# A change to a kernel

A Trainium2 kernel in raw Bass. Each change is traced through the code before it is run; then its result is given, and at the end why.

## The inputs

From the reference program:

~~~python
D_MODEL = 1024
BATCH = 1
SEQ = 256
DEPTH = 2
CHUNK = 64
N_META = 16
Q_BLOCK = 128
EPS = 1e-6
ROPE_THETA = 10000.0
RET_HEADS = 4
RET_QK_DIM = 128
RET_V_DIM = 128
RET_QK_W = RET_HEADS * RET_QK_DIM
RET_WIDTH = RET_HEADS * RET_V_DIM
MLA_HEADS = 4
MLA_NOPE = 128
MLA_ROPE = 64
MLA_V = 128
MLA_Q_RANK = 256
MLA_KV_RANK = 128
MLA_WIDTH = MLA_HEADS * MLA_V
MIX_WIDTH = RET_WIDTH + MLA_WIDTH
IN_SIZES = (RET_QK_W, RET_QK_W, RET_WIDTH, RET_WIDTH, MLA_Q_RANK, MLA_KV_RANK, MLA_ROPE)
D_IN = sum(IN_SIZES)
IN_SPLITS = tuple(int(s) for s in np.cumsum(IN_SIZES)[:-1])
D_FF = 3584
N_EXPERTS = 8
TOP_K = 2
N_DENSE = (DEPTH + 1) // 2
N_MOE = DEPTH // 2
kernel_name = "hybrid_retention_mla_moe_chunk_causal"
_drawn_inputs = setup_inputs
def setup_inputs(seed: int = 0) -> dict:
    key = jax.random.key(seed)
    ks = jax.random.split(key, 24)
    f32 = jnp.float32
    def nrm(k, shape, fan_in):
        return jax.random.normal(k, shape, f32) * (fan_in ** -0.5)
    def gain(k, shape):
        return 1.0 + 0.02 * jax.random.normal(k, shape, f32)
    return {
        "x": jax.random.normal(ks[0], (BATCH, SEQ, D_MODEL), f32),
        "meta_tokens": jax.random.normal(ks[1], (N_META, D_MODEL), f32),
        "attn_norm": gain(ks[2], (DEPTH, D_MODEL)),
        "w_in": nrm(ks[3], (DEPTH, D_MODEL, D_IN), D_MODEL),
        "q_norm": gain(ks[4], (DEPTH, MLA_Q_RANK)),
        "w_uq": nrm(ks[5], (DEPTH, MLA_Q_RANK, MLA_HEADS * (MLA_NOPE + MLA_ROPE)), MLA_Q_RANK),
        "kv_norm": gain(ks[6], (DEPTH, MLA_KV_RANK)),
        "w_ukv": nrm(ks[7], (DEPTH, MLA_KV_RANK, MLA_HEADS * (MLA_NOPE + MLA_V)), MLA_KV_RANK),
        "ret_out_gain": gain(ks[8], (DEPTH, RET_WIDTH)),
        "mla_out_gain": gain(ks[9], (DEPTH, MLA_WIDTH)),
        "w_out": nrm(ks[10], (DEPTH, MIX_WIDTH, D_MODEL), MIX_WIDTH),
        "ffn_norm": gain(ks[11], (DEPTH, D_MODEL)),
        "dense_w_gate": nrm(ks[12], (N_DENSE, D_MODEL, D_FF), D_MODEL),
        "dense_w_up": nrm(ks[13], (N_DENSE, D_MODEL, D_FF), D_MODEL),
        "dense_w_down": nrm(ks[14], (N_DENSE, D_FF, D_MODEL), D_FF),
        "router_w": nrm(ks[15], (N_MOE, D_MODEL, N_EXPERTS), D_MODEL),
        "moe_w_gate": nrm(ks[16], (N_MOE, N_EXPERTS, D_MODEL, D_FF), D_MODEL),
        "moe_w_up": nrm(ks[17], (N_MOE, N_EXPERTS, D_MODEL, D_FF), D_MODEL),
        "moe_w_down": nrm(ks[18], (N_MOE, N_EXPERTS, D_FF, D_MODEL), D_FF),
        "final_norm": gain(ks[19], (D_MODEL,)),
    }
def setup_inputs(seed=0):
    import zlib
    import numpy as np
    out = dict(_drawn_inputs(seed))
    spreads = {}
    factors = {'ret_out_gain': 4.641, 'final_norm': 8.163, 'q_norm': 3.572, 'ffn_norm': 3.396}
    for name, (base, spread) in spreads.items():
        noise = np.random.default_rng([zlib.crc32(name.encode()), seed]).standard_normal(out[name].shape)
        drawn = base * np.exp(spread * noise) if base else spread * noise
        out[name] = __import__('jax').numpy.asarray(drawn.astype(out[name].dtype))
    for name, factor in factors.items():
        out[name] = (out[name] * factor).astype(out[name].dtype)
    return out
~~~

## The kernel

This version passes the check below. Parts that the changes do not touch are left out, as marked.

~~~python
from contextlib import ExitStack
import numpy as np
import concourse.bass as bass
from concourse import mybir
F32 = mybir.dt.float32
F32R = mybir.dt.float32r
I32 = mybir.dt.int32
ALU = mybir.AluOpType
ACT = mybir.ActivationFunctionType
AX = mybir.AxisListType
P = 128
D = 1024
DK = D // P
META = 16
FRAMES = 256
# ... lines 16 to 18 left out
HEADS = 4
QR, KVR = 256, 128
ROPE = 64
SCALE = (P + ROPE) ** -0.5
DFF = 3584
EXPERTS = 8
# ... lines 25 to 30 stand in the diff
UNIT = 2048
SLOTS = 6
HSLOTS = 3
MOE_SLOTS = SLOTS + 2 * HSLOTS
UQ_COLS, UKV_COLS = 1536, 1024
DECAY, MASK = 384, 416
T1_COLS, T2_COLS = HEADS * DECAY + MASK, L
ATTN_UNITS = 18
CHUNKS = DFF // 256
FFN_UNITS = 3 * CHUNKS
DENSE_AT = ATTN_UNITS
ATTN1_AT = ATTN_UNITS + FFN_UNITS
MOE_AT = 2 * ATTN_UNITS + FFN_UNITS
FF_GROUPS = 4
FQ = DFF // (4 * FF_GROUPS)
FF_TILES = 4 * FQ // P
EXPERT_UNITS = FF_GROUPS * (DK + (FF_TILES + 1) // 2)
N_UNITS = MOE_AT + EXPERTS * EXPERT_UNITS
ROUNDS = -(-FRAMES // CAP)
PASSES = ROUNDS * EXPERTS
SLOT_COLS = PASSES + 1
# ... lines 52 to 56 left out
C_ID = 4 * L
C_TRI, C_IOTA = C_ID + P, C_ID + 2 * P
C_LOW = C_IOTA + P
C_ROW = C_LOW + EXPERTS * EXPERTS
# ... lines 61 to 86 left out
FFN_POS = {key: n for n, key in enumerate(FFN_ORDER)}
MOE_ORDER = moe_order()
MOE_POS = {key: m for m, key in enumerate(MOE_ORDER)}
def moe_cols(key):
    return 8 * FQ if key[0] == "w" else D * min(2, FF_TILES - 2 * key[2])
def is_direct(n):
    return (n - (ATTN1_AT if n >= ATTN1_AT else 0)) in DIRECT
PIECES = [(0, slice(j * 512, (j + 1) * 512), j, j == 3) for j in range(4)]
PIECES += [(1, slice(j * 1024, (j + 1) * 1024), 3, j == 1) for j in range(2)]
SPLIT_OF = {}
DIRECT_OF = {}
for _n in range(MOE_AT):
    _t = DIRECT_OF if is_direct(_n) else SPLIT_OF
    _t[_n] = len(_t)
MOE_SPLIT = len(SPLIT_OF)
UNIT_OF = {v: k for k, v in SPLIT_OF.items()}
def build(nc, stream, h0, gains, router_w, fnorm, consts, out):
    with ExitStack() as ctx:
        def sb(name, shape, dt=F32):
            return ctx.enter_context(nc.sbuf_tensor(name, shape, dt))
        def sem(name):
            return ctx.enter_context(nc.semaphore(name))
        ring_at = -(-nc.sbuf_base // 32) * 32
        ring = sb("ring", [P, SLOTS, UNIT])
        w_hi = sb("w_hi", [P, HSLOTS, UNIT], F32R)
        w_lo = sb("w_lo", [P, HSLOTS, UNIT], F32R)
        moe_ring = nc.alloc_sbuf_tensor_at("moe_ring", [P, MOE_SLOTS, UNIT], F32, offset=ring_at)
        hT = sb("hT", [P, DK, L])
        sq = sb("sq", [P, 8 * L])
        sq3 = sq[:, :].rearrange("p (k t) -> p k t", k=8)
        scratch = sb("scratch", [P, SCRATCH])
        parts = sb("parts", [P, 24 * L], F32R)
# ... lines 119 to 124 left out
        g_sb = sb("g_sb", [P, G_COLS])
        c_sb = sb("c_sb", [P, C_COLS])
        rw_sb = sb("rw_sb", [P, DK, EXPERTS])
        rw_gain = sb("rw_gain", [P, DK, EXPERTS])
        ones = sb("ones", [P, P])[:, :]
        warm = sb("warm", [P, 1])
        eps_sb = sb("eps_sb", [P, 1])
        nmx = sb("nmx", [P, HEADS, 3])
        sums = sb("sums", [P, HEADS, 3])
        rounds_sb = sb("rounds_sb", [P, 2], I32)
        r_row = sb("r_row", [P, L])
        cos_r, sin_r = sb("cos_r", [P, L]), sb("sin_r", [P, L])
        slot_sb = sb("slot_sb", [P, TILES_OF, SLOT_COLS, 3], I32)
        slot_gate = sb("slot_gate", [P, SLOT_COLS, TILES_OF])
        slot_norm = sb("slot_norm", [P, SLOT_COLS, TILES_OF])
# ... lines 140 to 145 stand in the diff
        hn_rows = nc.dram_tensor("hn_rows", (FRAMES, D), F32).ap()
        acc_rows = nc.dram_tensor("acc_rows", (FRAMES + CAP, D), F32).ap()
        slot_rows = nc.dram_tensor("slot_rows", (CAP * SLOT_COLS, 3), I32).ap()
        at = [0]
        def carve(n):
            a = scratch[:, at[0]:at[0] + n]
            at[0] += n
            assert at[0] <= SCRATCH, at[0]
            return a
        def carve3(a, b):
            return carve(a * b).rearrange("p (a b) -> p a b", a=a)
# ... lines 157 to 159 left out
        qpe, kpe, ckv, cq = carve3(2, L), carve(L), carve(L), carve3(2, L)
        raw = carve3(3, L)
        turned = rg[:, 0:3, :]
        rot = carve(L)
# ... lines 164 to 171 left out
        G = carve3(2, CAP)
        graded = carve(512)
        route = carve3(EXPERTS, 2)
        far = carve3(2, EXPERTS)
        logit, sel, gate = carve3(2, EXPERTS), carve3(2, EXPERTS), carve3(2, EXPERTS)
        cmp_a, cmp_b = carve3(2 * EXPERTS, EXPERTS), carve3(2 * EXPERTS, EXPERTS)
# ... lines 178 to 184 stand in the diff
        h_flat = hT[:, :, :].rearrange("p k t -> p (k t)")
        xt = h_flat[:, 0:TILES_OF * DK * TOK].rearrange("p (s c) -> p s c", s=TILES_OF)
        a_moe = h_flat[:, TILES_OF * DK * TOK:TILES_OF * (DK * TOK + FQ)].rearrange("p (s c) -> p s c", s=TILES_OF)
        ht = carve(FF_GROUPS * TILES_OF * FQ).rearrange("p (b s c) -> p b s c", b=FF_GROUPS, s=TILES_OF)
        assert at[0] <= GAIN_AT
        gain_row = scratch[:, GAIN_AT:GAIN_AT + D]
# ... lines 191 to 195 left out
        place = scratch[:, GAIN_AT + 2 * D:GAIN_AT + 2 * D + 2 * EXPERTS].rearrange("p (t e) -> p t e", t=2)
# ... lines 197 to 200 left out
        banks = ctx.enter_context(nc.psum_tensor("bank", [P, 8, 512], F32))
        bank = [banks[:, i, :] for i in range(8)]
        slot_in = [sem(f"slot_in{i}") for i in range(MOE_SLOTS)]
        direct_used, split_hi, split_lo, w_used = sem("direct_used"), sem("split_hi"), sem("split_lo"), sem("w_used")
# ... lines 205 to 220 left out
        sc_done, sc_free, p1_ready, exp_done, p2_ready = (
            sem("sc_done"), sem("sc_free"), sem("p1_ready"), sem("exp_done"), sem("p2_ready"))
        pt_done, pt_free, rs_done, decayed = sem("pt_done"), sem("pt_free"), sem("rs_done"), sem("decayed")
        silu_g, mix_ready, wo_done = sem("silu_g"), sem("mix_ready"), sem("wo_done")
        gu_done, silu_done, a_ready, d_done = sem("gu_done"), sem("silu_done"), sem("a_ready"), sem("d_done")
        link_sem = sem("vector_link")
# ... lines 227 to 233 stand in the diff
        g_ready, gt_done, xg_ready = sem("g_ready"), sem("gt_done"), sem("xg_ready")
        table_set, table_out, table_link, pair_set, slot_out, table_in = (
            sem("table_set"), sem("table_out"), sem("table_link"), sem("pair_set"), sem("slot_out"), sem("table_in"))
        ranked, gates_in = sem("ranked"), sem("gates_in")
        gates_ready, hn_out, rows_in, rows_set = sem("gates_ready"), sem("hn_out"), sem("rows_in"), sem("rows_set")
        acc_out, acc_in = sem("acc_out"), sem("acc_in")
# ... lines 240 to 244 left out
        def col(c, n=P):
            return c_sb[:, c:c + n]
        ident, tri = col(C_ID), col(C_TRI)
        def gain(c):
            return g_sb[:, c:c + 1]
        def slot(unit):
            return ring[:, unit % SLOTS, :]
        def moe_place(m):
            s = m % MOE_SLOTS
            if s < SLOTS:
                return s
            n = MOE_SPLIT - HSLOTS + (s - SLOTS) // 2
            return SLOTS + n % HSLOTS + HSLOTS * (s % 2)
        def moe_unit(m):
            return moe_ring[:, moe_place(m), 0:moe_cols(MOE_ORDER[m])]
        def moe_arrivals(m):
            return 16 * ((MOE_AT // SLOTS if m % MOE_SLOTS < SLOTS else 0) + m // MOE_SLOTS + 1)
        def arrived(eng, unit):
            eng.wait_ge(slot_in[unit % SLOTS], 16 * (unit // SLOTS + 1))
        def split(eng, unit):
            n = SPLIT_OF[unit]
            eng.wait_ge(split_lo, n + 1)
            return w_hi[:, n % HSLOTS, :], w_lo[:, n % HSLOTS, :]
# ... lines 268 to 285 left out
        def _(sp):
            def load(n, cols=UNIT):
                if n >= SLOTS:
                    old = n - SLOTS
                    if is_direct(old):
                        sp.wait_ge(direct_used, DIRECT_OF[old] + 1)
                    else:
                        sp.wait_ge(split_lo, SPLIT_OF[old] + 1)
                sp.dma_start(ring[:, n % SLOTS, 0:cols], stream[n, :, 0:cols]).then_inc(slot_in[n % SLOTS], 16)
            for u, c, i, end in PIECES:
                sp.dma_start(ring[:, u, c], stream[u, :, c]).then_inc(slot_in[u] if end else first_in[i], 16)
            load(2)
            load(3)
            sp.dma_start(c_sb[:, :], consts).then_inc(const_in, 16)
            sp.dma_start(rw_sb[:, :, :], router_w).then_inc(rw_in, 16)
            for n in range(4, MOE_AT):
                b = n - ATTN1_AT if n >= ATTN1_AT else n
                load(n, used_cols.get(b, UNIT) if b < ATTN_UNITS else UNIT)
# ... lines 304 to 330 stand in the diff
            sp.dma_start(out[0:P, :], res[:, 0, :]).then_inc(out_stored, 16)
            sp.wait_ge(res_ready, 2)
            sp.dma_start(out[P:2 * P, 0:512], res[:, 1, 0:512]).then_inc(out_stored, 16)
            sp.wait_ge(out_stored, 48)
        @block.gpsimd
        def _(pool):
# ... lines 337 to 343 left out
            g = g_sb[:, G_FFN + DK:G_FFN + 2 * DK].unsqueeze(2).to_broadcast([P, DK, EXPERTS])
            nc.gpsimd.tensor_tensor(rw_gain[:, :, :], rw_sb[:, :, :], g, ALU.mult).then_inc(rw_ready, 1)
            nc.gpsimd.iota(slot_sb[:, 0, :, 0:1], [[0, SLOT_COLS]], base=FRAMES, channel_multiplier=1).then_inc(table_set, 1)
# ... lines 347 to 351 left out
            pool.dma_start(slot_rows.rearrange("(c n) w -> c n w", c=CAP), slot_sb[0:CAP, 0, :, :]).then_inc(table_out, 16)
            pool.wait_ge(const_in, 16)
            pool.dma_start(acc_rows[FRAMES:FRAMES + CAP, :], c_sb[0:CAP, 0:D]).then_inc(acc_out, 16)
# ... lines 355 to 359 left out
            def step(ins):
                table_step[0] += 1
                ins.then_inc(table_link, 1)
                pool.wait_ge(table_link, table_step[0])
            def pick(dst, tmp, hot, values):
                step(nc.gpsimd.tensor_tensor(tmp, hot, values, ALU.mult))
                step(nc.gpsimd.tensor_tensor(tmp[:, :, 0:4], tmp[:, :, 0:4], tmp[:, :, 4:8], ALU.add))
                step(nc.gpsimd.tensor_tensor(tmp[:, :, 0:2], tmp[:, :, 0:2], tmp[:, :, 2:4], ALU.add))
                step(nc.gpsimd.tensor_tensor(dst, tmp[:, :, 0:1], tmp[:, :, 1:2], ALU.add))
            pool.wait_ge(ranked, 1)
            pick(v12[:, :, 0:1], gate, oh1, logit)
            pick(v12[:, :, 1:2], gate, oh2, logit)
            step(nc.gpsimd.tensor_tensor(v12[:, :, 2:3], v12[:, :, 1:2], v12[:, :, 0:1], ALU.subtract))
# ... lines 373 to 379 stand in the diff
            step(nc.gpsimd.tensor_scalar(slot_up2, slot_f, float(2 * CAP * SLOT_COLS), float(EXPERTS - CAP * SLOT_COLS), ALU.is_ge, ALU.mult))
            step(nc.gpsimd.tensor_tensor(slot_up, slot_f, slot_up, ALU.add))
            step(nc.gpsimd.tensor_tensor(slot_up, slot_up, slot_up2, ALU.add))
            step(nc.gpsimd.tensor_copy(tok_slot[:, :].rearrange("p (t i) -> p t i", t=2), slot_up))
            pair_gate = tok_pair[:, :, 1:2].bitcast(F32).rearrange("p (t i) n -> p t i n", t=2)
# ... lines 385 to 392 left out
            for n in range(4):
                pool.indirect_dma_start(
                    out=slot_rows, out_offset=bass.IndirectOffsetOnAxis(ap=tok_slot[:, n:n + 1], axis=0),
                    in_=tok_pair[:, n, :], in_offset=None).then_inc(slot_out, 16)
            pool.wait_ge(slot_out, 64)
            for q in range(4):
                pool.dma_start(slot_sb[TOK * q:TOK * (q + 1), :, :, :],
                               slot_rows.rearrange("(s t n) w -> t s n w", s=TILES_OF, t=TOK)).then_inc(table_in, 16)
            pool.wait_ge(table_in, 64)
            step(nc.gpsimd.tensor_copy(row_f[:, :, :].unsqueeze(3), slot_sb[:, :, :, 0:1]))
            step(nc.gpsimd.tensor_scalar(row_f[:, :, :], row_f[:, :, :], 4.0, col(C_QUARTER, 1), ALU.mult, ALU.add))
            step(nc.gpsimd.tensor_copy(row_of[:, :, :], row_f[:, :, :]))
            by_pass = slot_sb[:, :, :, :].rearrange("p s n w -> p n s w")
            nc.gpsimd.tensor_copy(slot_norm[:, 1:SLOT_COLS, :].unsqueeze(3), by_pass[:, 1:SLOT_COLS, :, 2:3].bitcast(F32)).then_inc(gates_ready, 1)
            nc.gpsimd.tensor_copy(slot_gate[:, :, :].unsqueeze(3), by_pass[:, :, :, 1:2].bitcast(F32)).then_inc(gates_ready, 1)
            step(nc.gpsimd.tensor_copy(slot_tok[:, :, 0, :].unsqueeze(3), by_pass[:, :, :, 0:1]))
            nc.gpsimd.tensor_scalar(slot_tok[:, :, 1, :], slot_tok[:, :, 0, :], float(P), None, ALU.subtract).then_inc(gates_ready, 1)
# ... lines 410 to 421 left out
            def rows_of(n):
                for s in range(TILES_OF):
                    pool.indirect_dma_start(
                        out=x_rows[:, s, :], out_offset=None, in_=hn_quarters,
                        in_offset=bass.IndirectOffsetOnAxis(ap=row_of[:, s, n:n + 1], axis=0),
                        bounds_check=4 * FRAMES - 1, oob_is_err=False).then_inc(rows_in, 16)
            def add_rows(n):
                for s in range(TILES_OF):
                    pool.wait_ge(ye_ready, TILES_OF * n + s + 1)
                    pool.indirect_dma_start(
                        out=acc_quarters, out_offset=bass.IndirectOffsetOnAxis(ap=row_of[:, s, n:n + 1], axis=0),
                        in_=ye[:, s, :], in_offset=None, compute_op=ALU.add).then_inc(acc_out, 16)
            def passes(first):
                for n in range(first, first + EXPERTS):
# ... lines 436 to 440 left out
            def take_back(count):
                pool.wait_ge(acc_out, 32 + 16 * TILES_OF * (count - 1))
                pool.dma_start(acc[:, :, :], acc_rows[0:FRAMES, :].rearrange("(t p) d -> p t d", t=2)).then_inc(acc_in, 16)
            passes(0)
            pool.wait_ge(rounds_ready, 1)
            rounds = pool.value_load(rounds_sb[0:1, 0:1], min_val=1, max_val=ROUNDS)
            with pool.If(rounds > 1):
                for r in range(1, ROUNDS):
                    passes(r * EXPERTS)
                take_back(PASSES)
            with pool.Else():
                take_back(EXPERTS)
# ... lines 453 to 466 stand in the diff
            def mm3(dst, sta, mov, start, stop, inc=None):
                mm(dst, sta[0], mov[0], start, False)
                mm(dst, sta[1], mov[0], False, False)
                mm(dst, sta[0], mov[1], False, stop, inc)
            def keep_clock(count, b=6):
                for _ in range(count):
                    mm(bank[b][:, 0:P], ones, ones, True, True)
            def square_sum(n):
                pe.wait_ge(sq_summed, n + 1)
                mm(norm_bank(n)[:, 0:L], ones, sq3[:, 3, :], True, True, ms_done)
            def attention(layer):
# ... lines 478 to 484 left out
                def proj(name, unit, half):
# ... lines 486 to 497 left out
                    if half:
                        used_up.append((w_used, 1))
                def proj_first(names):
# ... lines 501 to 505 left out
                    for k in range(DK):
                        if layer == 0 and k == DK - 2:
                            split(pe, u0)
                        elif layer == 0 and k % 2 == 0:
# ... lines 510 to 514 left out
                    used_up.append((w_used, 1))
                def ones_sum(name, srcs):
                    dst = rot_bank(name)
                    for i, x in enumerate(srcs):
                        mm(dst, ones, x, i == 0, i == len(srcs) - 1, out_done if i == len(srcs) - 1 else None)
                def up_q(name):
# ... lines 521 to 526 left out
                    for k in range(2):
                        mm(dst, w[:, k, tile * P:(tile + 1) * P], cq[:, k, f0:L], k == 0, k == 1, out_done if k else None)
# ... lines 529 to 661 left out
                def wo(d, heads, last):
                    w = [x.rearrange("p (k c) -> p k c", k=DK)[:, :, (d % 2) * P:(d % 2 + 1) * P]
                         for x in split(pe, u0 + U_WO + d // 2)]
                    for k in heads:
# ... lines 666 to 670 left out
                        inc = wo_done if last and k == 3 else mla_read if (d, k) == (DK - 1, DK - 1) else None
# ... lines 672 to 703 left out
            def logits(k0, k1):
# ... lines 705 to 707 left out
                for k in range(k0, k1):
                    pe.wait_ge(h_added, added + k + 1)
                    for t in range(2):
                        p0 = TILES[t][0]
                        mm(bank[6 + t][:, 0:EXPERTS], hT[:, k, p0:p0 + P], rw_gain[:, k, :],
# ... lines 713 to 720 left out
            def dense():
                def gate_up(c):
                    for j, kind in enumerate("gu"):
                        w = [x.rearrange("p (k c) -> p k c", k=DK) for x in split(pe, DENSE_AT + FFN_POS[kind, c])]
                        first = c == 0 and j == 0
# ... lines 726 to 729 left out
                        for k0, k1 in GROUPS if first else [(0, DK)]:
                            if first:
                                pe.wait_ge(row_ready, DK + k1)
                            for f in range(2):
                                for k in range(k0, k1):
                                    last = f == 1 and k == DK - 1
                                    mm3(bank[2 * j + f][:, 0:L], [x[:, k, f * P:(f + 1) * P] for x in w],
                                        row(1, k), k == 0, k == DK - 1, (gu_done if j else g_done) if last else None)
                        used_up.append((w_used, 1))
                        if first:
                            square_sum(1)
                def down(c):
# ... lines 742 to 751 left out
                    used_up.append((w_used, 1))
# ... lines 753 to 757 left out
            def routing():
# ... lines 759 to 761 left out
                mm(b[:, 0:8], tri, sel[:, 0, :], True, True)
                mm(b[:, 8:16], ones, sel[:, 0, :], True, False)
                mm(b[:, 8:16], tri, sel[:, 1, :], False, True, pos_done)
                mm(bank[3][:, 0:8], ones, sel[:, 0, :], True, False)
                mm(bank[3][:, 0:8], ones, sel[:, 1, :], False, True, total_done)
            def gather_first():
                pe.wait_ge(g_ready, 1)
                for half in range(2):
                    pe.wait_ge(gained_ready, 2 * half + 2)
                    for i in range(4):
                        for t in range(2):
                            d = 4 * half + i
# ... lines 774 to 790 stand in the diff
                                inc = None
                                if q == 3 and s == TILES_OF - 1:
                                    inc = w_used
# ... lines 794 to 819 stand in the diff
                        pe.wait_ge(ht_ready, it * (FF_GROUPS * TILES_OF) + TILES_OF * g + s + 1)
                        if s == TILES_OF - 1:
                            scatter_last(0)
                        for f in range(FF_TILES):
                            w = arrival(("d", g, f // 2)).rearrange("p (f n) -> p f n", n=D)
                            down_tile(g, f, s, w, y_tile if f == FF_TILES - 1 else None)
# ... lines 826 to 831 left out
                if last:
# ... lines 833 to 836 left out
            def scatter_last(s):
                pe.wait_ge(tokens_set, 1)
                pe.wait_ge(y_copied, s + 1)
                for half in range(2):
                    for t in range(2):
                        for q in (2 * half, 2 * half + 1):
                            r = slice(TOK * q, TOK * (q + 1))
# ... lines 844 to 848 left out
            pe.wait_ge(ones_set, 4)
            keep_clock(16)
            attention(0)
            dense()
            attention(1)
            keep_clock(5, 3)
# ... lines 855 to 864 stand in the diff
        @block.scalar
        def _(act):
            A = nc.scalar.activation
            def high(n):
                arrived(act, UNIT_OF[n])
                if n >= HSLOTS:
                    act.wait_ge(w_used, n - HSLOTS + 1)
                A(w_hi[:, n % HSLOTS, :], slot(UNIT_OF[n]), ACT.Copy).then_inc(split_hi, 1)
            def high_piece(piece):
                u, c, i, end = piece
                act.wait_ge(slot_in[u] if end else first_in[i], 16)
                A(w_hi[:, u, c], ring[:, u, c], ACT.Copy).then_inc(split_hi if end else first_hi, 1)
            def row_high(n, k):
                if n:
                    act.wait_ge(h_added, [0, 0, 8 + DK * (CHUNKS - 1)][n] + k + 1)
                elif k % 2 == 0:
# ... lines 881 to 889 left out
            def rows(n, late=(), mid=()):
                for k in range(DK):
# ... lines 892 to 899 left out
                    elif k == 6:
# ... lines 901 to 904 left out
            def attention(layer):
# ... lines 906 to 910 left out
                b = SPLIT_OF[base_of(layer)]
# ... lines 912 to 1054 left out
            def take_first(half):
                act.wait_ge(gt_done, half + 1)
                A(xt[:, :, half * P:(half + 1) * P].rearrange("p s (b t) -> p s b t", b=4),
                  bank[7 - half][:, 0:4 * CAP].rearrange("p (b s t) -> p s b t", b=4, s=TILES_OF), ACT.Copy).then_inc(xg_ready, 1 + half)
            def expert(it, final=False):
                A(norm_now[:, :], slot_norm[:, it, :], ACT.Copy).then_inc(norm_set, 1)
                act.wait_ge(norm_set, it + 1)
                for g in range(FF_GROUPS):
                    for s in range(TILES_OF):
                        if s < TILES_OF - 1:
                            act.wait_ge(e_gu, it * (FF_GROUPS * 2) + 2 * g + s + 1)
                        else:
                            act.wait_ge(w_used, it * EXPERT_UNITS + (MOE_SPLIT + MOE_POS["w", g, DK - 1] + 1))
                        if g:
                            act.wait_ge(e_af, it * (FF_GROUPS * TILES_OF) + TILES_OF * (g - 1) + s + 1)
                        A(sil_moe[:, s, :], bank[UP_BANKS[g][s]][:, 0:FQ], ACT.Silu, scale=norm_now[:, s:s + 1]).then_inc(e_silu, 1)
                if final:
                    return
                act.wait_ge(gates_ready, 3)
                act.wait_ge(acc_out, it * (16 * TILES_OF) + 32)
                for s in range(TILES_OF):
                    if s < TILES_OF - 1:
                        act.wait_ge(y_done, it * 2 + s + 1)
                    else:
                        act.wait_ge(w_used, it * EXPERT_UNITS + (MOE_SPLIT + EXPERT_UNITS))
                    A(ye[:, s, :], bank[DOWN_BANKS[s]][:, 0:256], ACT.Copy, scale=slot_gate[:, it, s:s + 1]).then_inc(ye_ready, 1)
                A(warm[:, :], eps_sb[:, :], ACT.Copy).then_inc(y_free, 1)
# ... lines 1082 to 1112 left out
            act.wait_ge(rounds_ready, 1)
            act.wait_ge(table_set, 5)
            last = act.value_load(rounds_sb[0:1, 1:2], min_val=EXPERTS - 1, max_val=PASSES - 1)
# ... lines 1116 to 1141 left out
        def _(dve):
            V = nc.vector
            chain = [0]
            def link(ins, inc=None):
                if inc is not None:
                    ins.then_inc(inc, 1)
                    dve.wait_ge(inc, 1)
                    return
                chain[0] += 1
                ins.then_inc(link_sem, 1)
                dve.wait_ge(link_sem, chain[0])
            def low(n):
                dve.wait_ge(split_hi, n + 1)
                V.tensor_tensor(w_lo[:, n % HSLOTS, :], slot(UNIT_OF[n]), w_hi[:, n % HSLOTS, :].bitcast(F32),
                                ALU.subtract).then_inc(split_lo, 1)
            def low_piece(piece):
                u, c, i, end = piece
                dve.wait_ge(split_hi if end else first_hi, (u if end else i) + 1)
                V.tensor_tensor(w_lo[:, u, c], ring[:, u, c], w_hi[:, u, c].bitcast(F32),
                                ALU.subtract).then_inc(split_lo if end else first_lo, 1)
            def row_low(n, k):
                dve.wait_ge(row_hi, n * DK + k + 1)
                high_part, low_part = row(n, k)
                V.scalar_tensor_tensor(out=low_part, in0=hT[:, k, :], scalar=row_gain(n, k), in1=high_part.bitcast(F32),
                                       op0=ALU.mult, op1=ALU.subtract).then_inc(row_ready, 1)
            def half_squares(n):
                dve.wait_ge(sq_ready, n * DK + 4)
                V.tensor_tensor(sq3[:, 2:4, :], sq3[:, 0:2, :], sq3[:, 2:4, :], ALU.add).then_inc(half_summed, 1)
            def sum_squares(n):
# ... lines 1171 to 1174 left out
                V.tensor_tensor(sq3[:, 3, :], sq3[:, 2, :], sq3[:, 3, :], ALU.add).then_inc(sq_summed, 1)
# ... lines 1176 to 1178 left out
            def attention(layer):
# ... lines 1180 to 1182 left out
                def rope(r):
# ... lines 1184 to 1204 left out
                    else:
                        V.tensor_tensor(dst, dst, rot[:, c], ALU.add).then_inc(rope_done, 1)
# ... lines 1207 to 1239 left out
                def rest_latent(half):
# ... lines 1241 to 1243 left out
                    V.tensor_tensor(dst, qn[:, x, f0:L], high_part.bitcast(F32), ALU.subtract).then_inc(mix_ready, 1)
                def rest(h):
                    dve.wait_ge(mix_hi, 6 * layer + h + 3)
                    high_part, dst = [x[:, h, f0:L] for x in ret_parts[layer]]
                    V.tensor_tensor(dst, qT[:, h, f0:L], high_part.bitcast(F32), ALU.subtract).then_inc(mix_ready, 1)
# ... lines 1249 to 1259 left out
                V.tensor_tensor(std[:, 0:2, :], std[:, 0:2, :], std[:, 2:3, :].to_broadcast([P, 2, L]), ALU.add).then_inc(mean_ready, 1)
# ... lines 1261 to 1322 left out
                for d in range(DK):
# ... lines 1324 to 1327 left out
                    V.tensor_tensor(hT[:, d, p0:L], hT[:, d, p0:L], bank[(d + 4) % 8][:, p0:L], ALU.add).then_inc(h_added, 1)
# ... lines 1329 to 1349 left out
            def dense():
                def add(c, ds):
                    for d in ds:
# ... lines 1353 to 1355 left out
                        V.tensor_tensor(hT[:, d, :], hT[:, d, :], bank[4 + d % 4][:, 0:L], ALU.add).then_inc(h_added, 1)
                for m, (kind, c) in enumerate(FFN_ORDER):
                    n = SPLIT_OF[DENSE_AT] + m + HSLOTS
# ... lines 1359 to 1362 left out
                    if kind == "u":
                        dve.wait_ge(silu_done, c + 1)
                        link(V.tensor_tensor(sil_dense, sil_dense, r_row[:, :].unsqueeze(1).to_broadcast([P, 2, L]), ALU.mult))
# ... lines 1366 to 1370 left out
                        if c:
                            add(c - 1, range(4))
                        dve.wait_ge(a_hi_ready, c + 1)
                        V.tensor_tensor(ad_lo[c % 2], a_dense, ad_hi[c % 2].bitcast(F32), ALU.subtract).then_inc(a_ready, 1)
                        if c:
                            add(c - 1, range(4, 8))
                    if m < FFN_UNITS - 2:
                        low(n)
                for d in range(DK):
                    add(CHUNKS - 1, (d,))
# ... lines 1381 to 1383 left out
            def routing():
                E = EXPERTS
                dve.wait_ge(lg_done, 1)
                for t in range(2):
                    x = V.tensor_copy(logit[:, t, :], bank[6 + t][:, 0:E])
                link(x)
                la = logit.unsqueeze(2).to_broadcast([P, 2, E, E])
                lb = logit.unsqueeze(3).to_broadcast([P, 2, E, E])
                earlier = col(C_LOW, E * E).rearrange("p (a b) -> p a b", a=E).unsqueeze(1).to_broadcast([P, 2, E, E])
                ca, cb = [x.rearrange("p (t a) b -> p t a b", t=2) for x in (cmp_a, cmp_b)]
                V.tensor_tensor(ca, la, lb, ALU.is_gt)
                link(V.tensor_tensor(cb, la, lb, ALU.is_equal))
                link(V.tensor_tensor(cb, cb, earlier, ALU.mult))
                link(V.tensor_tensor(ca, ca, cb, ALU.add))
                link(V.tensor_reduce(rank, ca, axis=AX.X, op=ALU.add))
                link(V.tensor_scalar(sel, rank, 2.0, None, ALU.is_lt), sel_ready)
                dve.wait_ge(tok_square, 4)
                V.tensor_tensor(dev_tok[:, :, 2:3], dev_tok[:, :, 0:1], dev_tok[:, :, 1:2], ALU.add).then_inc(tok_sum, 1)
                V.tensor_scalar(far, sel, -4096.0, 4096.0, ALU.mult, ALU.add)
                V.tensor_scalar(oh1, rank, 0.0, None, ALU.is_equal)
                link(V.tensor_scalar(oh2, rank, 1.0, None, ALU.is_equal), ranked)
                dve.wait_ge(pos_done, 1)
                for t in range(2):
                    x = V.tensor_tensor(route[:, 0:E, t], far[:, t, :], bank[2][:, t * E:(t + 1) * E], ALU.add)
                link(x)
                dve.wait_ge(tok_std, 1)
                link(V.reciprocal(dev_tok[:, :, 3:4], dev_tok[:, :, 2:3]))
                for t in range(2):
# ... lines 1412 to 1428 stand in the diff
                a = acc[:, t, half * 512:(half + 1) * 512].rearrange("p (q c) -> p q c", q=2)
                V.tensor_tensor(a, a, banks[:, 2 * half:2 * half + 2, t * 256:(t + 1) * 256], ALU.add).then_inc(acc_added, 1)
            def expert(it, final=False):
                if final:
                    dve.wait_ge(hn_out, 16)
                    for s in range(TILES_OF):
                        for t in range(2):
                            x = V.tensor_scalar(into_tokens[:, s, t * P:(t + 1) * P], col(C_IOTA), slot_tok[:, it, t, s:s + 1],
                                                slot_gate[:, it, s:s + 1], ALU.is_equal, ALU.mult)
                    x.then_inc(tokens_set, 1)
                for g in range(FF_GROUPS):
                    for s in range(TILES_OF):
                        n = TILES_OF * g + s + 1
                        dve.wait_ge(e_silu, it * (FF_GROUPS * TILES_OF) + n)
                        V.scalar_tensor_tensor(out=a_moe[:, s, :], in0=bank[UP_BANKS[g][s]][:, FQ:2 * FQ], scalar=slot_norm[:, it, s:s + 1],
                                               in1=sil_moe[:, s, :], op0=ALU.mult, op1=ALU.mult).then_inc(e_af, 1)
                        dve.wait_ge(e_af, it * (FF_GROUPS * TILES_OF) + n)
                        V.transpose(ht[:, g, s, :], a_moe[:, s, :]).then_inc(ht_ready, 1)
                if final:
                    return
                dve.wait_ge(w_used, it * EXPERT_UNITS + (MOE_SPLIT + MOE_POS["w", FF_GROUPS - 1, DK - 1] + 1))
                dve.wait_ge(gates_ready, 3)
                dve.wait_ge(rows_in, it * (16 * TILES_OF) + 16 * TILES_OF)
                for s in range(TILES_OF):
                    V.transpose(xt[:, s, :], x_rows[:, s, :]).then_inc(xg_ready, 1)
            link(V.memset(rot, 0.0))
# ... lines 1455 to 1466 left out
            low(SPLIT_OF[DENSE_AT] + 2)
            dense()
            low(SPLIT_OF[ATTN1_AT] + 1)
            half_squares(2)
            sum_squares(2)
            low(SPLIT_OF[ATTN1_AT] + 2)
            attention(1)
            routing()
            dve.wait_ge(rounds_ready, 1)
            dve.wait_ge(table_set, 5)
            last = dve.value_load(rounds_sb[0:1, 1:2], min_val=EXPERTS - 1, max_val=PASSES - 1)
            with dve.Fori(0, last) as it:
                expert(it)
            expert(last, final=True)
            def eps_of(t):
                dve.wait_ge(fsq, t + 1)
                V.tensor_scalar(fin[:, t, 2:3], fin[:, t, 0:1], EPS, None, ALU.add).then_inc(fin_eps, 1)
# ... lines 1484 to 1596 left out
~~~

## The check

Each version is built for the chip and then run in the instruction-level simulator with its race detector on. The run must end, and the outputs must be finite and agree with the reference within bounds. A version can fail by a data race, a semaphore race, a deadlock, NaN or inf, wrong values, a read of memory that it has not written, or a refusal by the build. The simulator fills memory that was never written with NaN and refuses most reads of bytes that still belong to an earlier tile.

## Change 1, to the kernel above

~~~diff
--- before.py
+++ after.py
@@ -25,6 +25,7 @@
 CAP = 96
 TOK = 32
 TILES_OF = CAP // TOK
+SMALL = CAP - TOK
 BIG = 1e30
 SCRATCH = 13632
 GAIN_AT = 10144
@@ -140,6 +141,9 @@
         slot_tok = sb("slot_tok", [P, SLOT_COLS, 2, TILES_OF])
         row_f = sb("row_f", [P, TILES_OF, SLOT_COLS])
         row_of = sb("row_of", [P, TILES_OF, SLOT_COLS], I32)
+        order_sb = sb("order_sb", [P, EXPERTS, 1], I32)
+        at_pass = sb("at_pass", [P, EXPERTS])
+        key, least, smallest = sb("key", [P, EXPERTS]), sb("least", [P, EXPERTS]), sb("smallest", [P, 4])
         norm_now = sb("norm_now", [P, TILES_OF])
         tok_pair = sb("tok_pair", [P, 4, 3], I32)
         tok_slot = sb("tok_slot", [P, 4], I32)
@@ -178,7 +182,7 @@
         rank = carve3(2, EXPERTS)
         oh1, oh2 = carve3(2, EXPERTS), carve3(2, EXPERTS)
         v12 = carve3(2, 4)
-        cnt = carve(4)
+        cnt, v_total = carve(4), carve(EXPERTS)
         fin = carve3(2, 4)
         res = carve3(2, D)
         dev_tok = carve3(2, 4)
@@ -227,7 +231,7 @@
         lg_done, sel_ready, pos_done = sem("lg_done"), sem("sel_ready"), sem("pos_done")
         gexp_in, gexp_out = sem("gexp_in"), sem("gexp_out")
         tok_done, tok_free = sem("tok_done"), sem("tok_free")
-        rounds_ready = sem("rounds_ready")
+        rounds_ready, order_ready = sem("rounds_ready"), sem("order_ready")
         e_gu, e_silu, e_af, total_done = sem("e_gu"), sem("e_silu"), sem("e_af"), sem("total_done")
         ht_ready, y_done, y_free = sem("ht_ready"), sem("y_done"), sem("y_free")
         ye_ready, sc_out, acc_added = sem("ye_ready"), sem("sc_out"), sem("acc_added")
@@ -304,27 +308,31 @@
                 if n == ATTN1_AT + U_T2:
                     sp.wait_ge(rope_done, 2 * N_ROPES)
                     sp.dma_start(gain_row, fnorm[:, 1, :]).then_inc(gain_in, 16)
-            def load_round(r):
-                with sp.Fori(0, EXPERTS) as e:
-                    it = r * EXPERTS + e
-                    for m, key in enumerate(MOE_ORDER):
-                        if m < SLOTS:
-                            old = MOE_AT - SLOTS + m
-                            if is_direct(old):
-                                sp.wait_ge(direct_used, DIRECT_OF[old] + 1)
-                            else:
-                                sp.wait_ge(split_lo, SPLIT_OF[old] + 1)
-                        elif m < MOE_SLOTS:
-                            sp.wait_ge(w_used, MOE_SPLIT - HSLOTS + (m - SLOTS) // 2 + 1)
-                        sp.wait_ge(w_used, it * EXPERT_UNITS + (MOE_SPLIT + m - MOE_SLOTS + 1))
-                        sp.dma_start(moe_unit(m), stream[e * EXPERT_UNITS + (MOE_AT + m), :, 0:moe_cols(key)]).then_inc(
-                            slot_in[m % MOE_SLOTS], 16)
-            load_round(0)
+            def load_expert(it, e):
+                for m, key in enumerate(MOE_ORDER):
+                    if m < SLOTS:
+                        old = MOE_AT - SLOTS + m
+                        if is_direct(old):
+                            sp.wait_ge(direct_used, DIRECT_OF[old] + 1)
+                        else:
+                            sp.wait_ge(split_lo, SPLIT_OF[old] + 1)
+                    elif m < MOE_SLOTS:
+                        sp.wait_ge(w_used, MOE_SPLIT - HSLOTS + (m - SLOTS) // 2 + 1)
+                    sp.wait_ge(w_used, it * EXPERT_UNITS + (MOE_SPLIT + m - MOE_SLOTS + 1))
+                    sp.dma_start(moe_unit(m), stream[e * EXPERT_UNITS + (MOE_AT + m), :, 0:moe_cols(key)]).then_inc(
+                        slot_in[m % MOE_SLOTS], 16)
+            def load_others(r):
+                with sp.Fori(1, EXPERTS) as n:
+                    load_expert(r * EXPERTS + n, sp.value_load(order_sb[0:1, n, :], min_val=1, max_val=EXPERTS - 1))
+            load_expert(0, 0)
+            sp.wait_ge(order_ready, 1)
+            load_others(0)
             sp.wait_ge(rounds_ready, 1)
             rounds = sp.value_load(rounds_sb[0:1, 0:1], min_val=1, max_val=ROUNDS)
             with sp.If(rounds > 1):
                 with sp.Fori(1, rounds) as r:
-                    load_round(r)
+                    load_expert(r * EXPERTS, 0)
+                    load_others(r)
             with sp.Else():
                 sp.nop()
             sp.wait_ge(res_ready, 1)
@@ -373,7 +381,8 @@
             pool.wait_ge(g_ready, 1)
             nc.gpsimd.tensor_tensor(v12[:, :, 2:3], v12[:, :, 2:3], dev_tok[:, :, 3:4], ALU.mult).then_inc(gexp_in, 1)
             step(nc.gpsimd.tensor_scalar(place, route[:, 0:EXPERTS, 0:2].rearrange("p e t -> p t e"), float(SLOT_COLS), None, ALU.mult))
-            step(nc.gpsimd.tensor_tensor(place, place, col(C_IOTA, EXPERTS).unsqueeze(1).to_broadcast([P, 2, EXPERTS]), ALU.add))
+            pool.wait_ge(order_ready, 1)
+            step(nc.gpsimd.tensor_tensor(place, place, at_pass[:, :].unsqueeze(1).to_broadcast([P, 2, EXPERTS]), ALU.add))
             pick(slot_f[:, :, 0:1], placed, oh1, place)
             pick(slot_f[:, :, 1:2], placed, oh2, place)
             step(nc.gpsimd.tensor_scalar(slot_up, slot_f, float(CAP * SLOT_COLS), float(EXPERTS - CAP * SLOT_COLS), ALU.is_ge, ALU.mult))
@@ -453,14 +462,14 @@
         @block.tensor
         def _(pe):
             used_up = []
-            def release(i, inc):
+            def release(i, inc, count=1):
                 if inc is not None:
-                    i.then_inc(inc, 1)
+                    i.then_inc(inc, count)
                 elif used_up:
                     i.then_inc(*used_up.pop(0))
                 return i
-            def mm(dst, lhsT, rhs, start, stop, inc=None):
-                return release(nc.tensor.matmul(dst, lhsT, rhs, start=start, stop=stop), inc)
+            def mm(dst, lhsT, rhs, start, stop, inc=None, count=1):
+                return release(nc.tensor.matmul(dst, lhsT, rhs, start=start, stop=stop), inc, count)
             def turn(dst, src, inc=None):
                 n = src.shape[0]
                 return release(nc.tensor.transpose(dst, src, ident[0:n, 0:n]), inc)
@@ -774,17 +783,19 @@
                             mm(bank[7 - half][:, i * CAP:(i + 1) * CAP], res[:, t, d * P:(d + 1) * P], G[:, t, :], t == 0, t == 1,
                                gt_done if i == 3 and t == 1 else None)
                 pe.wait_ge(tok_free, 4)
-            def expert(it, last=False):
+            def expert(it, last=False, tiles=range(TILES_OF)):
                 def arrival(key):
                     m = MOE_POS[key]
                     pe.wait_ge(slot_in[m % MOE_SLOTS], it * (16 * EXPERT_UNITS // MOE_SLOTS) + moe_arrivals(m))
                     return moe_unit(m)
+                def both(s):
+                    return s + 1 if s == tiles[0] else 1
                 def up(g):
                     if g == 0:
                         pe.wait_ge(xg_ready, it * TILES_OF + TILES_OF)
                     for k in range(DK):
                         w = arrival(("w", g, k)).rearrange("p (q c) -> p q c", q=4)
-                        for s in range(TILES_OF):
+                        for s in tiles:
                             if k == 0 and TILES_OF * g + s >= 5:
                                 pe.wait_ge(e_af, it * (FF_GROUPS * TILES_OF) + TILES_OF * g + s - 4)
                             for q in range(4):
@@ -794,26 +805,26 @@
                                 elif q == 3 and k == DK - 1:
                                     inc = e_gu
                                 mm(bank[UP_BANKS[g][s]][TOK * q:TOK * (q + 1), 0:2 * FQ], xt[:, s, k * TOK:(k + 1) * TOK],
-                                   w[:, q, :], k == 0, k == DK - 1, inc)
-                def down_tile(g, f, s, w, inc=None):
+                                   w[:, q, :], k == 0, k == DK - 1, inc, both(s) if inc is e_gu else 1)
+                def down_tile(g, f, s, w, inc=None, count=1):
                     for q in range(4):
                         mm(bank[DOWN_BANKS[s]][TOK * q:TOK * (q + 1), 0:256], ht[:, g, s, f * TOK:(f + 1) * TOK],
                            w[:, f % 2, q * 256:(q + 1) * 256], g == 0 and f == 0, g == FF_GROUPS - 1 and f == FF_TILES - 1,
-                           inc if q == 3 else None)
+                           inc if q == 3 else None, count)
                 def down(g):
                     for f in range(FF_TILES):
                         w = arrival(("d", g, f // 2)).rearrange("p (f n) -> p f n", n=D)
-                        for s in range(TILES_OF):
+                        for s in tiles:
                             if f == 0:
                                 pe.wait_ge(ht_ready, it * (FF_GROUPS * TILES_OF) + TILES_OF * g + s + 1)
-                                if g == 0 and s == 0:
+                                if g == 0 and s == tiles[0]:
                                     pe.wait_ge(y_free, it + 1)
                             inc = None
                             if s == TILES_OF - 1 and (f % 2 or f == FF_TILES - 1):
                                 inc = w_used
                             elif g == FF_GROUPS - 1 and f == FF_TILES - 1:
                                 inc = y_done
-                            down_tile(g, f, s, w, inc)
+                            down_tile(g, f, s, w, inc, both(s) if inc is y_done else 1)
                 def down_by_tiles():
                     g = FF_GROUPS - 1
                     for s in range(TILES_OF):
@@ -855,10 +866,10 @@
             routing()
             keep_clock(2, 6)
             gather_first()
+            for it in range(EXPERTS - 2):
+                expert(it, tiles=range(TILES_OF - SMALL // TOK, TILES_OF) if it == 1 else range(TILES_OF))
             pe.wait_ge(rounds_ready, 1)
             last = pe.value_load(rounds_sb[0:1, 1:2], min_val=EXPERTS - 1, max_val=PASSES - 1)
-            for it in range(EXPERTS - 2):
-                expert(it)
             with pe.Fori(EXPERTS - 2, last) as it:
                 expert(it)
             expert(last, last=True)
@@ -1412,17 +1423,38 @@
                     x = V.tensor_scalar(G[:, t, :], col(C_IOTA, CAP), route[:, 0, t:t + 1], dev_tok[:, t, 3:4],
                                         ALU.is_equal, ALU.mult)
                 x.then_inc(g_ready, 1)
-                dve.wait_ge(total_done, 1)
-                link(V.tensor_reduce(cnt[:, 0:1], bank[3][:, 0:8], axis=AX.X, op=ALU.max))
-                V.tensor_scalar(cnt[:, 1:2], cnt[:, 0:1], float(CAP), float(PASSES - EXPERTS), ALU.is_gt, ALU.mult)
-                link(V.tensor_scalar(cnt[:, 2:3], cnt[:, 0:1], float(CAP), float(ROUNDS - 1), ALU.is_gt, ALU.mult))
                 gained(1)
-                V.tensor_scalar(rounds_sb[:, 1:2], cnt[:, 1:2], EXPERTS - 1.0, None, ALU.add)
-                V.tensor_scalar(rounds_sb[:, 0:1], cnt[:, 2:3], 1.0, None, ALU.add).then_inc(rounds_ready, 1)
                 dve.wait_ge(gexp_out, 1)
                 link(V.tensor_scalar(v12[:, :, 3:4], v12[:, :, 2:3], 1.0, None, ALU.add))
                 link(V.reciprocal(v12[:, :, 3:4], v12[:, :, 3:4]))
                 V.tensor_tensor(v12[:, :, 2:3], v12[:, :, 2:3], v12[:, :, 3:4], ALU.mult).then_inc(gates_in, 1)
+                ordering()
+            def ordering():
+                E = EXPERTS
+                number, total = col(C_IOTA, E), bank[3][:, 0:E]
+                which, behind, next_up = smallest[:, 0:1], smallest[:, 1:2], smallest[:, 2:3]
+                V.memset(at_pass[:, 0:1], 0.0)
+                dve.wait_ge(total_done, 1)
+                link(V.scalar_tensor_tensor(out=key[:, :], in0=total, scalar=float(E), in1=number, op0=ALU.mult, op1=ALU.add))
+                link(V.tensor_reduce(smallest[:, 3:4], key[:, 1:E], axis=AX.X, op=ALU.min))
+                link(V.tensor_scalar(least[:, :], key[:, :], smallest[:, 3:4], None, ALU.is_equal))
+                V.scalar_tensor_tensor(out=v_total, in0=least[:, :], scalar=float(CAP - SMALL), in1=total, op0=ALU.mult, op1=ALU.add)
+                link(V.tensor_tensor(key[:, :], least[:, :], number, ALU.mult))
+                V.tensor_reduce(cnt[:, 0:1], v_total, axis=AX.X, op=ALU.max)
+                link(V.tensor_reduce(which, key[:, :], axis=AX.X, op=ALU.add))
+                V.tensor_scalar(behind, which, -1.0, float((CAP - SMALL) * SLOT_COLS + 1), ALU.mult, ALU.add)
+                V.tensor_scalar(next_up, which, 1.0, None, ALU.add)
+                V.tensor_scalar(cnt[:, 1:2], cnt[:, 0:1], float(CAP), float(PASSES - EXPERTS), ALU.is_gt, ALU.mult)
+                V.tensor_scalar(cnt[:, 2:3], cnt[:, 0:1], float(CAP), float(ROUNDS - 1), ALU.is_gt, ALU.mult)
+                link(V.tensor_scalar(key[:, :], number, which, None, ALU.is_lt))
+                V.tensor_scalar(rounds_sb[:, 1:2], cnt[:, 1:2], EXPERTS - 1.0, None, ALU.add)
+                V.tensor_scalar(rounds_sb[:, 0:1], cnt[:, 2:3], 1.0, None, ALU.add).then_inc(rounds_ready, 1)
+                V.tensor_scalar(v_total, number, next_up, None, ALU.is_lt)
+                link(V.tensor_tensor(key[:, :], key[:, :], number, ALU.add))
+                link(V.tensor_tensor(order_sb[:, :, 0], number, v_total, ALU.subtract))
+                V.scalar_tensor_tensor(out=at_pass[:, 1:E], in0=least[:, 1:E], scalar=behind, in1=key[:, 1:E],
+                                       op0=ALU.mult, op1=ALU.add)
+                link(V.tensor_copy(order_sb[:, 1, :], which), order_ready)
             def add_out(j):
                 t, half = j % 2, j // 2
                 dve.wait_ge(sc_out, half + 1)
~~~

### Trace

1. The diff, hunk by hunk.
- `SMALL = CAP - TOK` = 64.
- New SBUF: `order_sb`, `at_pass`, `key`, `least`, `smallest`.
- `cnt` gains a carved neighbour `v_total` (8 columns of scratch).
- New semaphore `order_ready`.
- SP: `load_round` becomes `load_expert` plus `load_others`, which reads the expert number from `order_sb`.
- Pool: `place` adds `at_pass` in place of `C_IOTA`, after `order_ready`.
- PE: `release` and `mm` take `count`; `expert` takes `tiles`; `both(s)` scales `e_gu` and `y_done`.
- PE: `pe.wait_ge(rounds_ready, 1)` moves from before the static passes to after them. Pass 1 runs tiles 1 and 2 only.
- DVE: the reads of `bank[3][:, 0:8]` move from before `gained(1)` into `ordering()`, after `gates_in`.

2. Is the permutation right? `key` = 8·total + number, so entries differ modulo 8 and the minimum over 1..7 marks exactly one expert. Expert 0 cannot match it. Take `which` = 5. `key` becomes (number < 5) + number, which gives 2,3,4,5 for experts 1..4 and 5,6,7 for 5..7. `behind` = -5 + 32·SLOT_COLS + 1, so `at_pass[5]` = 1 + 32·SLOT_COLS: pass 1, slot 32 onward. `order_sb` = number - (number < 6), that is -1,0,1,2,3,4,6-1..., which needs care at index 5: 5 - 1 = 4, and index 6 keeps 6.

3. The list in step 2 corrected: indices 0..7 give -1,0,1,2,3,4,6,7, and the last copy puts 5 at index 1. Passes 1..7 therefore load 5,1,2,3,4,6,7, matching `at_pass`. Index 0 is never loaded, since `sp.Fori(1, EXPERTS)` starts at 1.

4. Does shifting the smallest expert by 32 slots overflow? `v_total` adds 32 to its total, so a count above 64 sets `rounds` to 3. The largest position is 255 + 32 = 287, below 3·96 = 288. Rounds after the first use all tiles.

5. Semaphore counts in pass 1. At g = 0, tile 1 finishes with `e_gu` +2, from 8 to 10. ACT waits for 9 (s = 0) and 10 (s = 1), then `w_used` for s = 2. Tile 2 still gives every `w_used`. At g = 3 the waits are 15 and 16, and four jumps of 2 from 8 reach 16. `y_done` goes 2 to 4; ACT waits for 3 and 4. No count is lost, and PE's n = 5 wait of `e_af` 13 is met by tile 0's stale pass through ACT and DVE.

6. Can stale tile 0 do harm? ACT and DVE read banks that PE wrote earlier, and with distance 5 in the `e_af` waits, n = 8 waits for n = 3's read and n = 11 for n = 6's. The next pass begins after `down(3)` has waited on `ht_ready` 12·it + 11 and + 12, which follow all the reads. Tile 0's slots are empty and its output goes through the same table rows as any empty slot; the lines setting their default gate are left out.

7. DVE chain in `ordering()`. `which` is linked before `behind` and `next_up`; those two and `cnt[:, 1:3]` precede the linked `key` comparison; the second `v_total` precedes the linked `key` add before `order_sb` reads it. The Vector queue is FIFO, and the Trainium skill's page on VectorE says one intervening op also removes the stale read. The only PSUM input per instruction is `total`. These operands are legal.

8. SP and pool. Expert 0 needs no order, so PE can start. `order_ready` follows `gexp_out`, and the pool issues `gexp_in` before its new wait, so there is no cycle there. Every reader of `order_sb` and `at_pass` waits for `order_ready`. The added tensors are 144 bytes per partition; the full totals and the carve sum are left out.

9. Which waits left with the moved hunk? Before, PE ran `pe.wait_ge(rounds_ready, 1)` ahead of `expert(0)`, and DVE raised `rounds_ready` after its only read of bank 3. Now `expert(0)` follows `gather_first()` directly. DVE reads bank 3 twice, in `key = total * E + number` and in `in1=total` for `v_total`, both after `gained(1)`, `gexp_out` and `gates_in`. So the question is: what holds PE's next write of bank 3 behind those reads?

10. PE's printed waits on that path: `g_ready` and `gained_ready` 2 and 4 precede the reads in DVE order. `tok_free` 4 has no printed incrementer. `xg_ready` 3 comes from `take_first`, gated by `gt_done`. `slot_in` for expert 0 comes from `load_expert(0, 0)`, ahead of SP's `order_ready`. `e_af` is first awaited at 3g + s = 5, that is g = 1, s = 2. None of the identified ones before that `e_af` wait follows the `total` reads.

11. Is bank 3 written before that first `e_af` wait? `UP_BANKS`, `DOWN_BANKS` and the order of `up` and `down` are left out. The wait `TILES_OF * g + s - 4` fits five up banks reused in turn, all first written at n = 0..4 without a DVE wait. `add_out` reads `banks[:, 2 * half:2 * half + 2, ...]`, so `scatter_last` accumulates in banks 0..3. `scatter_last(0)` runs before tile 2's down matmuls and waits for `tokens_set` 1 and only `y_copied` 1. Down banks 1 and 2 therefore cannot lie in 0..3. With three down banks outside 0..3, bank 3 is an up bank, first written at n ≤ 4.

12. Two escapes remain. If bank 3 is `DOWN_BANKS[0]`, its first write waits on `ht_ready` 1, which DVE raises after `ordering()`. If `down(0)` preceded `up(1)`, an up bank used only at n = 3 or 4 would be ordered too; but then the `e_af` wait at n = 5 would be idle, which speaks against it. Time is no guard: the 96 matmuls of `up(0)` probably outlast the DVE chain, yet no semaphore says so. The Trainium skill's PSUM page asks for PSUM to be semaphore-guarded by bank and quadrant, and reports no hardware arbitration.

13. Weighing. The permutation, the counts of 2 and the stale tile hold. The fault likely to be met first is the unordered pair on PSUM bank 3: DVE's reads of `total` in `ordering()` against PE's start of `expert(0)`, since with the reads now after `gained(1)` the moved `rounds_ready` wait would have been the only visible order. It rests on the inferred up banks. The forecast is a data race reported in the first expert pass.

Verdict before the run: it fails with a data race (chance of passing: 27 in 100).

### Result

The version failed with a data race.

~~~text
PsumBankConflict: PSUM bank conflict (core 0): PE WRITE(bank) and the earlier DVE READ(bank) both use PSUM bank 3, partitions 0-31, and nothing orders them: the earlier instruction is DVE instruction #569 and engine PE is only synchronized with DVE instructions through #561.
Prior Instruction I-14986 : DVE TensorScalarPtr wait:S[vector_link]>=100 out=[dt.float32@scratch_set+4588:[[13632, 128], [1, 8]]] in=[dt.float32@least_set:[[8, 128], [1, 8]], 32, dt.float32@bank_set+1536:[[4096, 128], [1, 8]]] op0=AluOpType.mult reverse0=False op1=AluOpType.add reverse1=False apply_transpose=False is_tensor_scalar_addr=False is_scalar_tensor_tensor=True is_tensor_tensor_scan=False negate_second_output=False 
Current Instruction I-6559 :  PE Matmult wait:S[slot_in8]>=16 out=[dt.float32@bank_set+1536:[[4096, 32], [1, 448]]] in=[dt.float32@moe_ring_49_set+16384:[[24576, 128], [1, 448]], dt.float32@hT_set:[[2176, 128], [1, 32]]] start_tensor_calc=True stop_tensor_calc=False tile_size=(128, 32) tile_position=(0, 0) 
~~~

## Trying a fix

Steps 9 to 11 found this: PE's Matmult (wait slot_in8 >= 16) writes bank 3 while DVE #569, the scalar_tensor_tensor reading least and total, is unordered. PE knows DVE through #561, likely gained(1)'s last. Copying total before gained(1) covers both reads and keeps PE's early start.

~~~diff
--- before.py
+++ after.py
@@ -1424,4 +1424,6 @@
                                         ALU.is_equal, ALU.mult)
                 x.then_inc(g_ready, 1)
+                dve.wait_ge(total_done, 1)
+                link(V.tensor_copy(v_total, bank[3][:, 0:E]))
                 gained(1)
                 dve.wait_ge(gexp_out, 1)
@@ -1432,8 +1434,7 @@
             def ordering():
                 E = EXPERTS
-                number, total = col(C_IOTA, E), bank[3][:, 0:E]
+                number, total = col(C_IOTA, E), v_total
                 which, behind, next_up = smallest[:, 0:1], smallest[:, 1:2], smallest[:, 2:3]
                 V.memset(at_pass[:, 0:1], 0.0)
-                dve.wait_ge(total_done, 1)
                 link(V.scalar_tensor_tensor(out=key[:, :], in0=total, scalar=float(E), in1=number, op0=ALU.mult, op1=ALU.add))
                 link(V.tensor_reduce(smallest[:, 3:4], key[:, 1:E], axis=AX.X, op=ALU.min))
~~~

PE waits for gained_ready 4 before expert(0), and the copy precedes gained(1), so no DVE read of bank 3 remains unordered. total_done precedes gather_first on PE, so the wait adds no cycle. The in-place update of v_total is elementwise, after linked producers. Risks are scratch reuse behind v_total in left-out lines, and a fault hidden in pass 1's counts of 2, its stale tile 0, or the order_sb loads. Chance of passing: 77 in 100.

The patched version passed the check.

The pass confirms that the copy before `gained(1)` orders the remaining read of bank 3; no chip ran the patched version. This cures the fault: the data dependence moves to `v_total`. That `gained_ready` 4 follows the copy rests on the left-out body of `gained`, and the pass bears it out. Given up: DVE's wait for `total_done` and the linked copy again precede `gained(1)`. A PE wait for `rounds_ready` before pass 0's group 1 would likely also serve, if no earlier matmul of that pass writes bank 3; it was not run.

## Why change 1 failed

The write that met the read covers 2·FQ = 448 columns with the start flag, so it belongs to an up tile; its `hT_set` offset 0 gives k = 0 and s = 0. With 12 slots, slot 8 at its first MoE count is m = 8, likely group 1, n = 3, before the first `e_af` wait.

The rule is the one that the message states: two engines on one PSUM bank and quadrant need an order between them. The Trainium skill's PSUM page says that the hardware neither arbitrates nor stalls: an overlap raises `PSUM_COLLISION`. Before the change, DVE's read came ahead of `gained(1)`, so PE's `gained_ready` 4 wait already supplied the order, and the `rounds_ready` wait did too. By the code, a write before the read would also overwrite the totals. How often timing on a chip brings this about was not measured.

The trace in hindsight. Steps 9 to 11 decided it. The bank part was inferred from left-out `UP_BANKS` and `DOWN_BANKS`; the message confirms that bank 3 is an up bank. It also settles step 12's two escapes: a down tile writes 256 columns, not 448, and the first write, likely in `up(1)`, did run unordered. Step 10's doubt over `tok_free` closes too, since what PE knows of DVE ends before the reads. The passing run found no fault in the permutation, the counts of 2 or the stale tile that step 13 held sound.

Step 2 is false in "-1,0,1,2,3,4,6-1...": index 6 gives 6, as step 3 lists. The counts 96, 144 bytes, 13 and 287 recompute correctly.

To carry over. When a semaphore wait is moved later or a PSUM read is moved down its queue, list every bank the old wait guarded, and find the first write of that bank by the other engine, including groups whose reuse wait starts only at a later index.
